# A change to a kernel

A Trainium2 kernel in raw Bass. Each change is traced through the code before it is run; then its result is given, and at the end why.

## The inputs

From the reference program:

~~~python
D_MODEL = 2048
BATCH = 1
SEQ = 256
DEPTH = 4
N_MIXERS = 4
N_SSD = (DEPTH + 3) // 4
N_FOX = (DEPTH + 2) // 4
N_MLA = (DEPTH + 1) // 4
N_S5 = DEPTH // 4
ALPHA = (2.0 * DEPTH) ** 0.25
BETA = (8.0 * DEPTH) ** -0.25
LN_EPS = 1e-5
RMS_EPS = 1e-6
Q_BLOCK = 128
SSD_EXPAND = 2
SSD_D_INNER = SSD_EXPAND * D_MODEL
SSD_HEADDIM = 64
SSD_HEADS = SSD_D_INNER // SSD_HEADDIM
SSD_GROUPS = 8
SSD_STATE = 128
SSD_CONV = 4
SSD_CHUNK = 128
SSD_CONV_DIM = SSD_D_INNER + 2 * SSD_GROUPS * SSD_STATE
SSD_IN_DIM = SSD_D_INNER + SSD_CONV_DIM + SSD_HEADS
DT_PROJ_SCALE = 0.1
FOX_HEADS = 16
FOX_HEAD_DIM = D_MODEL // FOX_HEADS
FOX_WIDTH = FOX_HEADS * FOX_HEAD_DIM
FOX_IN_DIM = 4 * FOX_WIDTH + FOX_HEADS
FGATE_PROJ_SCALE = 0.1
MLA_HEADS = 16
MLA_Q_RANK = 512
MLA_KV_RANK = 512
MLA_NOPE = 128
MLA_ROPE = 64
MLA_V = 128
MLA_WIDTH = MLA_HEADS * MLA_V
MLA_IN_DIM = MLA_Q_RANK + MLA_KV_RANK + MLA_ROPE + MLA_WIDTH
ROPE_BASE = 10000.0
S5_WIDTH = D_MODEL
S5_GROUP = 16
def setup_inputs(seed=0):
    out = dict(first_inputs(seed))
    for name, value in second_inputs(seed + 1).items():
        if name != "x":
            out[name + "_2"] = value
    return out
def setup_inputs(seed=0):
    import zlib
    import numpy as np
    out = dict(_drawn_inputs(seed))
    spreads = {}
    factors = {'ssd_conv_b': 5.59,
     'ssd_norm_w': 8.0,
     'mla_q_norm': 8.0,
     'mla_kv_norm': 8.0,
     's5_lambda_re': 64.0,
     's5_lambda_im': 64.0,
     's5_log_step': 64.0,
     's5_b_re': 64.0,
     's5_b_im': 64.0,
     's5_c_re': 64.0,
     's5_c_im': 64.0,
     's5_d': 6.666,
     's5_w_glu': 2.892,
     's5_b_glu': 8.0,
     'g_mix_2': 3.149,
     'diff_lambda_2': 4.531,
     'diff_subln_2': 5.566,
     'g_cross_2': 8.0,
     'g_mem_2': 8.0,
     'g_ffn_2': 4.094,
     'conv_b_2': 28.654,
     'g_final_2': 7.703}
    for name, (base, spread) in spreads.items():
        noise = np.random.default_rng([zlib.crc32(name.encode()), seed]).standard_normal(out[name].shape)
        drawn = base * np.exp(spread * noise) if base else spread * noise
        out[name] = jnp.asarray(drawn.astype(out[name].dtype))
    for name, factor in factors.items():
        out[name] = (out[name] * factor).astype(out[name].dtype)
    return out
~~~

## The kernel

This version passes the check below. Parts that the changes do not touch are left out, as marked.

~~~python
from contextlib import ExitStack
import numpy as np
import concourse.bass as bass
from concourse import mybir
F32 = mybir.dt.float32
F32R = mybir.dt.float32r
I32 = mybir.dt.int32
ACT = mybir.ActivationFunctionType
ALU = mybir.AluOpType
AX = mybir.AxisListType
P = 128
T = 256
TT = T // P
D = 2048
KC = D // P
N = 512
# ... lines 17 to 19 left out
LEAD = 3
# ... lines 21 to 28 left out
MEM_HEADS = 4
# ... lines 30 to 32 left out
CKV_SLOT = S5_SLOT + 64
MIX_SLOT = CKV_SLOT + 8
CROSS_SLOT = MIX_SLOT + 8 * 12
FFN_SLOT = CROSS_SLOT + 8
SLOTS = FFN_SLOT + 11 * 12
def weight_stream(w):
    stream = np.zeros((SLOTS, P, SLOT), np.float32)
    at = [0]
    def put(*pieces):
        column = 0
        for m, r, k, c, n in pieces:
            kc = max(x[2] for x in pieces)
# ... lines 45 to 153 left out
C_ID, C_TRI, C_TRIQ, C_ONES = 0, 128, 256, 384
# ... lines 155 to 181 left out
    add = np.zeros((16, 512), np.float32)
# ... lines 183 to 191 left out
    con, hot, add = shape_constants()
# ... lines 193 to 224 left out
class At:
    def __init__(self, first, step=0, it=None):
        self.first, self.step, self.it = first, step, it
    def plus(self, k):
        return At(self.first + k, self.step, self.it)
    def half(self):
        assert self.step % 2 == 0
        return At(self.first // 2, self.step // 2, self.it)
    def times(self, k):
        return At(self.first * k, self.step * k, self.it)
    def value(self):
        return self.first if self.it is None else self.it * self.step + self.first
def wait(engine, sem, at, k=0):
    at = at.plus(k) if isinstance(at, At) else At(at + k)
    if at.it is not None:
        assert at.step + at.first > 0
        engine.wait_ge(sem, at.value())
    elif at.first > 0:
        engine.wait_ge(sem, at.first)
class Claims:
# ... lines 245 to 252 left out
    def claim(self, pair):
        if self.it is None:
            self.used[pair] += 1
            return At(self.used[pair] - 1)
        self.local[pair] += 1
        return At(self.used[pair] - self.start * self.step[pair] + self.local[pair] - 1, self.step[pair], self.it)
# ... lines 259 to 261 left out
def program(nc, a, keep):
    def sb(name, shape, dt=F32, within=keep):
        return within.enter_context(nc.sbuf_tensor(name, shape, dt))
    def sem(name):
        return keep.enter_context(nc.semaphore(name))
    acc = sb("acc", [P, TT, D])
    XH = sb("XH", [P, KC, T], F32R)
    XL = sb("XL", [P, KC, T], F32R)
# ... lines 270 to 281 left out
    YH = sb("YH", [P, 4, T], F32R)
    YL = sb("YL", [P, 4, T], F32R)
# ... lines 284 to 290 left out
    ident = con[:, C_ID:C_ID + P]
# ... lines 292 to 296 left out
    with ExitStack() as s:
        src = sb("src", [P, TT, D], within=s)
# ... lines 299 to 326 left out
    with ExitStack() as s:
        nat = sb("nat", [P, 2, TT, N], within=s)
# ... lines 329 to 339 left out
        bias = sb("bias", [P, 384], within=s)
# ... lines 341 to 367 left out
        with ExitStack() as s2:
# ... lines 369 to 374 left out
            memk = sb("memk", [P, MEM_HEADS, T], within=s2)
            memv = small[:, :, :].rearrange("p (t c) n -> p t (c n)", t=TT)
            toep_row = toep[:, :, :].rearrange("p h t -> p (h t)")
            cprob = toep_row[:, 0:D].rearrange("p (h q k) -> p h q k", h=MEM_HEADS, q=TT)
            cprobT = toep_row[:, D:2 * D].rearrange("p (h n) -> p h n", h=MEM_HEADS)
            cmax = sb("cmax", [P, MEM_HEADS, TT], within=s2)
            csum = sb("csum", [P, MEM_HEADS, TT], within=s2)
# ... lines 382 to 416 left out
    banks = keep.enter_context(nc.psum_tensor("banks", [P, 8, N], F32))
    bank = [banks[:, i, :] for i in range(8)]
    pairs = [(bank[0], bank[1]), (bank[2], bank[3])]
# ... lines 420 to 425 left out
    lo_ready = sem("lo_ready")
    slots_used = sem("slots_used")
    free = [sem("pair0_free"), sem("pair1_free")]
# ... lines 429 to 436 left out
    half_done = sem("half_done")
# ... lines 438 to 532 left out
    o5_ready = sem("o5_ready")
    o5h_ready = sem("o5h_ready")
    o5l_ready = sem("o5l_ready")
    gnat_ready = sem("gnat_ready")
    unat2_ready = sem("unat2_ready")
    gT_done = sem("gT_done")
    gconv_ready = sem("gconv_ready")
    gtanh_ready = sem("gtanh_ready")
    uT2_done = sem("uT2_done")
    hidden_ready = sem("hidden_ready")
    fh_ready = sem("fh_ready")
    fl_ready = sem("fl_ready")
    mem_loaded = sem("mem_loaded")
    mix_loaded = sem("mix_loaded")
    bias_done = sem("bias_done")
# ... lines 548 to 553 stand in the diff
    cs_done = sem("cs_done")
    cmax_ready = sem("cmax_ready")
    cprob_ready = sem("cprob_ready")
    cpT_done = sem("cpT_done")
    cpT_ready = sem("cpT_ready")
    cpv_done = sem("cpv_done")
    co_nat = sem("co_nat")
    coT_done = sem("coT_done")
    coh_ready = sem("coh_ready")
    col_ready = sem("col_ready")
    fw_loaded = sem("fw_loaded")
    def slot_width(n):
        i = n.first + n.step * (n.it is not None)
        if i < 4 or i < FOX_SLOT - 16 and (i - 1) % 16 >= 12:
            return SLOT // 2
        r = n.first + n.step - MIX_SLOT
        if not 0 <= r < CROSS_SLOT - MIX_SLOT:
            return SLOT
        return 4 * 384 if r < 8 or (r - 8) % 12 < 8 else 2 * N
    EARLY = {x + LEAD for x in (FOX_SLOT, MLA_SLOT, S5_SLOT, MIX_SLOT, CROSS_SLOT, FFN_SLOT)}
    def split_high(act, n, early=False):
        if n.it is None and (n.first >= SLOTS or (n.first in EARLY and not early)):
            return
        wait(act, raw_loaded[n.first % RAWS], n.half().times(16), 16)
        wait(act, slots_used, n, 1 - PARTS)
        at = slice(0, slot_width(n))
        nc.scalar.activation(WH[:, n.first % PARTS, at], raw[:, n.first % RAWS, at], ACT.Copy).then_inc(hi_ready, 1)
    def split_low(dve, n, early=False):
        if n.it is None and (n.first >= SLOTS or (n.first in EARLY and not early)):
            return
        wait(dve, hi_ready, n, 1)
        at = slice(0, slot_width(n))
        nc.vector.tensor_tensor(WL[:, n.first % PARTS, at], raw[:, n.first % RAWS, at],
                                WH[:, n.first % PARTS, at].bitcast(F32), ALU.subtract).then_inc(lo_ready, 1)
# ... lines 588 to 591 left out
    def low_in_halves(pool, n):
# ... lines 593 to 595 left out
        for lo in (0, half):
            at = slice(lo, lo + half)
            ins = nc.gpsimd.tensor_tensor(WL[:, n % PARTS, at], raw[:, n % RAWS, at],
                                          WH[:, n % PARTS, at].bitcast(F32), ALU.subtract)
        ins.then_inc(lo_ready, 1)
    def products(pe, n, chunks, width, pair, first, last, xh=XH, xl=XL, k0=0, cols=None, done=True, only=None,
                 tts=range(TT)):
        wait(pe, lo_ready, n, 1)
        place = n.first % PARTS
        wh = WH[:, place, 0:chunks * width].rearrange("p (k n) -> p k n", k=chunks)
        wl = WL[:, place, 0:chunks * width].rearrange("p (k n) -> p k n", k=chunks)
        lo, hi = cols or (0, width)
        for k in only or range(chunks):
            for tt in tts:
                out = pairs[pair][tt][:, lo:hi]
                at = slice(tt * P, tt * P + P)
                start, stop = first and k == 0, last and k == chunks - 1
                nc.tensor.matmul(out, xh[:, k0 + k, at], wh[:, k, lo:hi], start=start, stop=False)
                nc.tensor.matmul(out, xh[:, k0 + k, at], wl[:, k, lo:hi], start=False, stop=False)
# ... lines 615 to 620 stand in the diff
        wh = WH[:, place, :].rearrange("p (k n) -> p k n", k=4)
        wl = WL[:, place, :].rearrange("p (k n) -> p k n", k=4)
        for k in ks:
            for c in range(4):
                out = banks[:, 2 * pair + c // 2, (c % 2) * T:(c % 2) * T + T]
                at = slice(c * P, c * P + P)
                start, stop = s == 0 and k == 0 and c % 2 == 0, s == 3 and k == 3 and c % 2 == 1
                nc.tensor.matmul(out, wh[:, k, at], XH[:, 4 * s + k, :], start=start, stop=False)
                nc.tensor.matmul(out, wl[:, k, at], XH[:, 4 * s + k, :], start=False, stop=False)
                ins = nc.tensor.matmul(out, wh[:, k, at], XL[:, 4 * s + k, :], start=False, stop=stop)
        if ks[-1] == 3:
            ins.then_inc(slots_used, 1)
    def out_products_of(pe, claims, n, c, pair, chunks=4, first=0):
        wait(pe, free[pair], claims.claim(pair))
        products(pe, n.plus(c), chunks, N, pair, True, True, YH, YL, k0=first)
    def begin_half(pe, claims, slot, chunks, begun, c, upto):
        if begun[c] == 0 and c % 2 == 0:
# ... lines 638 to 646 stand in the diff
                half_products(pe, At(slot + c), chunks, bank[c][:, :], tt, rest).then_inc(slots_used if tt else half_done, 1)
                if tt == 1 and c == 2 and i is not None:
                    turn_groups(pe, i, source, 0, 2)
        if i is not None:
            turn_groups(pe, i, source, 2, 4)
    def half_products(pe, n, chunks, out, tt, ks):
        wait(pe, lo_ready, n, 1)
        place = n.first % PARTS
        wh = WH[:, place, 0:chunks * N].rearrange("p (k n) -> p k n", k=chunks)
        wl = WL[:, place, 0:chunks * N].rearrange("p (k n) -> p k n", k=chunks)
        at = slice(tt * P, tt * P + P)
        for k in ks:
            nc.tensor.matmul(out, YH[:, k, at], wh[:, k, :], start=k == 0, stop=False)
# ... lines 660 to 666 stand in the diff
            products(pe, n.plus(s), 4, width, pair, s == 0, False, k0=4 * s, tts=(0,), done=False)
        turn_groups(pe, i, source, 4, 6)
        for s in range(2):
            pe.wait_ge(xl_ready, 8 * i + 4 + s + 1)
            products(pe, n.plus(s), 4, width, pair, s == 0, False, k0=4 * s, tts=(1,))
            turn_groups(pe, i, source, 6 + s, 7 + s)
# ... lines 673 to 679 stand in the diff
            dve.wait_ge(half_done, half_count[0])
        else:
            dve.wait_ge(slots_used, slot + c + 1)
        at = acc[:, tt, c * N:c * N + N]
        ins = nc.vector.tensor_tensor(at, at, bank[c][:, :], ALU.add)
        if c % 2:
            ins.then_inc(free[c // 2], 1)
        dve.drain()
        nc.vector.bn_stats(stats[:, tt, c, :], at)
    half_count = [0]
    def add_out(dve, n, c, pair):
        wait(dve, slots_used, n, c + 1)
        for tt in range(TT):
            at = acc[:, tt, c * N:c * N + N]
            ins = nc.vector.tensor_tensor(at, at, pairs[pair][tt][:, :], ALU.add)
        ins.then_inc(free[pair], 1)
    def evacuate(act, dst, pair, n, width=N):
        wait(act, slots_used, n, 1)
        for tt in range(TT):
            ins = nc.scalar.activation(dst[:, tt, 0:width], pairs[pair][tt][:, 0:width], ACT.Copy)
        ins.then_inc(free[pair], 1)
# ... lines 701 to 705 left out
    def narrow_products(pe, n, out):
# ... lines 707 to 714 left out
        ins.then_inc(slots_used, 1)
    def turn_groups(pe, i, source, lo, hi):
        for q in range(lo, hi):
# ... lines 718 to 724 left out
            for k in range(4):
                ins = nc.tensor.transpose(bank[4 + q % 4][:, k * P:k * P + P],
                                          rows_of(source, tt, slice((c + k) * P, (c + k + 1) * P)), ident)
            ins.then_inc(xt_done, 1)
    def turn_high(act, i, lo=0, hi=8):
        for q in range(lo, hi):
            tt, c = q // 4, 4 * (q % 4)
            if i == 5:
                act.wait_ge(slots_used, CKV_SLOT + 2 * (q % 4) + 2)
            act.wait_ge(xt_done, 8 * i + q + 1)
            nc.scalar.activation(XH[:, c:c + 4, tt * P:tt * P + P],
                                 bank[4 + q % 4][:, :].rearrange("p (k t) -> p k t", k=4), ACT.Copy).then_inc(xh_ready, 1)
    def turn_low(dve, i, lo=0, hi=8):
        for q in range(lo, hi):
            tt, c = q // 4, 4 * (q % 4)
            dve.wait_ge(xh_ready, 8 * i + q + 1)
            at = (slice(None), slice(c, c + 4), slice(tt * P, tt * P + P))
            nc.vector.tensor_tensor(XL[at], bank[4 + q % 4][:, :].rearrange("p (k t) -> p k t", k=4),
                                    XH[at].bitcast(F32), ALU.subtract).then_inc(xl_ready, 1)
    def scale_residual(dve):
        for tt in range(TT):
            nc.vector.tensor_scalar(acc[:, tt, :], acc[:, tt, :], ALPHA, None, ALU.mult)
        dve.drain()
    turn_after = {0: 0, 1: 0, 2: 1, 3: 2, 4: 3, 5: 5, 6: 6, 7: 7}
    HALVES = [(tt, slice(h * D // 2, (h + 1) * D // 2)) for tt in range(TT) for h in range(2)]
    def statistics(dve, source, c):
# ... lines 751 to 760 stand in the diff
            add_half(dve, slot, 1, c)
        if i is not None:
            turn_low(dve, i, 0, 2)
        add_half(dve, slot, 1, 3)
        norm(dve, 1)
        if i is not None:
            turn_low(dve, i, 2, 6)
            dve.wait_ge(lo_ready, slot + 3 + LEAD)
            split_low(dve, At(slot + 3 + LEAD))
            turn_low(dve, i, 6, 7)
            split_low(dve, At(slot + 4 + LEAD), True)
            turn_low(dve, i, 7, 8)
    def last_splits(act, slot, i, begun=False):
        if not begun:
            split_high(act, At(slot + LEAD))
        split_high(act, At(slot + 1 + LEAD))
        if i is not None:
            turn_high(act, i, 0, 2)
        split_high(act, At(slot + 2 + LEAD))
        if i is not None:
            turn_high(act, i, 2, 4)
        split_high(act, At(slot + 3 + LEAD))
        if i is not None:
            turn_high(act, i, 4, 6)
            split_high(act, At(slot + 4 + LEAD), True)
            turn_high(act, i, 6, 8)
    def aggregate(dve, tt, of=stats):
# ... lines 788 to 790 left out
    def layer_norm(r):
        def norm(dve, tt):
# ... lines 793 to 807 left out
    def rms_norm(r, source, target):
        def norm(dve, tt, of=stats):
            aggregate(dve, tt, of)
            one = slice(tt, tt + 1)
            nc.vector.tensor_tensor(powin[:, one], mv[:, tt, 0:1], mv[:, tt, 0:1], ALU.mult)
            dve.drain()
            nc.vector.scalar_tensor_tensor(powin[:, one], powin[:, one], RMS_EPS, mv[:, tt, 1:2], ALU.add,
                                           ALU.add).then_inc(pow_asked, 1)
            dve.wait_ge(norm_loaded, norm_count[r])
            dve.wait_ge(pow_done, ask("pow"))
            for t, at in HALVES:
                if t == tt:
                    nc.vector.scalar_tensor_tensor(rows_of(target, tt, at), rows_of(source, tt, at), powout[:, one],
                                                   gain[:, at], ALU.mult, ALU.mult).then_inc(src_ready, 1)
        return norm
# ... lines 823 to 826 left out
    def norm_powers(pool, slot=None, r=None):
        for tt in range(TT):
# ... lines 829 to 844 left out
    def ssd_tensor(pe, claims):
# ... lines 846 to 868 left out
        def group(g, n, first, last):
            if not first:
                turn_out(g.plus(-1))
            wait(pe, free[1], claims.claim(1))
# ... lines 873 to 876 left out
            wait(pe, free[0], claims.claim(0))
# ... lines 878 to 884 left out
            for k in range(6):
                for tt in range(TT):
                    source = natx[:, tt, k * P:k * P + P] if k < 4 else natbc[:, tt, (k - 4) * P:(k - 3) * P]
# ... lines 888 to 896 left out
            nc.tensor.transpose(bank[6][:, 0:P], xc[:, 4, 0:P], ident).then_inc(back_done, 1)
# ... lines 898 to 902 left out
            if first:
                wait(pe, free[1], claims.claim(1))
# ... lines 905 to 919 left out
            if not first and not last:
                wait(pe, free[0], claims.claim(0))
# ... lines 922 to 934 left out
    def ssd_scalar(act):
        def time_steps_one():
# ... lines 937 to 940 left out
            nc.scalar.activation(t3, t2, ACT.Ln, bias=1.0).then_inc(dt_exp, 1)
# ... lines 942 to 946 left out
        def high_out(g):
            wait(act, yt_done, g, 1)
            for k in range(4):
                ins = nc.scalar.activation(YH[:, k, :], bank[6 + k // 2][:, (k % 2) * T:(k % 2) * T + T], ACT.Copy,
                                           scale=nwg(g, k))
            ins.then_inc(yh_ready, 1)
        def exps(g, k):
            wait(act, seg_ready, g.times(4), k + 1)
            nc.scalar.activation(decay[:, k % 2, :, :], decay[:, k % 2, :, :], ACT.Exp).then_inc(decay_ready, 1)
        def group(g, n, first, last):
# ... lines 957 to 967 left out
            nc.scalar.activation(em[:, :, :, :].rearrange("p c e t -> p (c e t)")[:, 0:6 * T],
                                 xc[:, :, :].rearrange("p k t -> p (k t)"), ACT.Tanh, scale=0.5).then_inc(tanh_ready, 1)
# ... lines 970 to 972 left out
            nc.scalar.activation(bnat[:, :], bank[6][:, 0:P], ACT.Copy).then_inc(bnat_ready, 1)
# ... lines 974 to 979 left out
            nc.scalar.activation(tz[:, :, :], natz[:, :, :], ACT.Tanh, scale=0.5).then_inc(nat_ready, 1)
# ... lines 981 to 986 left out
            nc.scalar.activation(state[:, :], bank[5][:, :], ACT.Copy, scale=0.25).then_inc(state_ready, 1)
# ... lines 988 to 1012 left out
        wait(act, slots_used, FOX_SLOT - 4)
# ... lines 1014 to 1019 left out
    def ssd_vector(dve):
        dve.wait_ge(params_loaded, 16 * 5)
        nc.vector.tensor_scalar(hrow[:, :], hrow[:, :], 0.5, None, ALU.mult)
        def time_steps(n):
            wait(dve, slots_used, n, 1)
# ... lines 1025 to 1079 left out
        def weighted(g, k):
            c, half = k // 2, k % 2
            wait(dve, decay_ready, g.times(4), k + 1)
            nc.vector.tensor_tensor(em[:, c, 4 * half:4 * half + 4, :], decay[:, k % 2, :, :],
                                    cbm[:, c:c + 1, :].to_broadcast([P, 4, P]), ALU.mult).then_inc(m_ready, 1)
        def group(g, n, first, last):
# ... lines 1086 to 1127 left out
            flat = xc[:, :, :].rearrange("p k t -> p (k t)")
            nc.vector.scalar_tensor_tensor(flat, em[:, :, :, :].rearrange("p c e t -> p (c e t)")[:, 0:6 * T], 1.0,
                                           flat, ALU.add, ALU.mult).then_inc(x_silu, 1)
# ... lines 1131 to 1141 left out
            nc.vector.tensor_tensor(cbm[:, :, :], bank[7][:, 0:T].rearrange("p (c t) -> p c t", c=TT),
                                    triq.unsqueeze(1).to_broadcast([P, TT, P]), ALU.mult).then_inc(cb_ready, 1)
# ... lines 1144 to 1221 left out
    MLA_HEAD, MIX_HEAD, CROSS_HEAD = 16, 32, 48
# ... lines 1223 to 1225 left out
    SCALE = {"fox": 128.0 ** -0.5, "mla": 192.0 ** -0.5, "diff": 64.0 ** -0.5, "flat": 128.0 ** -0.5}
# ... lines 1227 to 1235 left out
        for j, at in enumerate((0, K_AT[kind])):
# ... lines 1237 to 1275 left out
        for tt in range(TT):
            ins = nc.tensor.transpose(bank[7][:, T + tt * P:T + tt * P + P], yh[:, tt, :], ident)
        ins.then_inc(headT_done, 1)
    def head_to_sbuf(act, m, p, pair, n, kind):
        wait(act, slots_used, n, 1)
        wait(act, head_ready, m, -1)
        for tt in range(TT):
            ins = nc.scalar.activation(nat[:, p, tt, 0:WIDTH[kind]], pairs[pair][tt][:, 0:WIDTH[kind]], ACT.Copy)
        ins.then_inc(free[pair], 1)
        act.drain()
        if kind == "fox":
            nc.scalar.activation(tzh[:, p, :, :], nat[:, p, :, 384:512], ACT.Tanh, scale=0.5).then_inc(head_nat, 1)
        else:
            act.drain().then_inc(head_nat, 1)
    def exponentials(act, m, kind):
        wait(act, logits_ready, m, 1)
        wait(act, probT_done, m)
        for c in range(2 if kind == "diff" else 1):
            for q, lo, keys in ((0, 0, P), (1, P, T)):
                nc.scalar.activation((prob, prob2)[c][:, lo:lo + keys], (logit, logit2)[c][:, lo:lo + keys], ACT.Exp,
                                     bias=nmax[:, c, q:q + 1], accum_out=psum_[:, c, q:q + 1])
        act.drain().then_inc(probs_ready, 1)
    def head_high(act, m, place, kind):
        wait(act, headT_done, m, 1)
        nc.scalar.activation(YH[:, place, :], bank[7][:, T:2 * T], ACT.Copy,
                             scale=subg[:, 0:1] if kind == "diff" else HEAD_SCALE[kind]).then_inc(headh_ready, 1)
    HEAD_SCALE = {"fox": 0.5, "mla": 0.5, "flat": 1.0}
# ... lines 1303 to 1362 left out
        for tt in range(TT):
# ... lines 1364 to 1381 left out
        for tt in range(TT):
            ins = nc.vector.tensor_scalar(yh[:, tt, :], yh[:, tt, :], powout[:, tt:tt + 1], None, ALU.mult)
        ins.then_inc(head_ready, 1)
    def head_low(dve, m, place, kind):
        wait(dve, headh_ready, m, 1)
        nc.vector.scalar_tensor_tensor(YL[:, place, :], bank[7][:, T:2 * T],
                                       subg[:, 0:1] if kind == "diff" else HEAD_SCALE[kind],
                                       YH[:, place, :].bitcast(F32), ALU.mult, ALU.subtract).then_inc(headl_ready, 1)
    def fox_tensor(pe, claims):
# ... lines 1391 to 1399 left out
        def body(m, n, first):
            o = 0
            for h in range(4):
# ... lines 1403 to 1406 left out
                else:
                    wait(pe, free[pair], claims.claim(pair))
# ... lines 1409 to 1437 left out
    def last_heads_tensor(pe, claims, m, kind, slot, i, source, chunks=4, begun=None):
        begun = begun or [0, 0, 0, 0]
# ... lines 1440 to 1457 left out
    def last_heads_scalar(act, m, kind, slot, i, places=4):
# ... lines 1459 to 1464 left out
    def last_heads_vector(dve, m, kind, slot, i, norm, places=4):
# ... lines 1466 to 1476 left out
    def fox_scalar(act):
        def forget_gates():
# ... lines 1479 to 1482 left out
            nc.scalar.activation(f3[:, :], f2[:, :], ACT.Ln, bias=1.0).then_inc(act_done, 1)
# ... lines 1484 to 1507 left out
    def fox_vector(dve):
        def forget_gates(n):
            dve.wait_ge(params_loaded, 16 * 6)
            wait(dve, slots_used, n, 1)
# ... lines 1512 to 1574 left out
    def mla_tensor(pe, claims):
        first_products(pe, claims, At(MLA_SLOT), N, 0, 2, acc)
        wait(pe, free[1], claims.claim(1))
# ... lines 1578 to 1581 left out
        wait(pe, free[1], claims.claim(1))
        products(pe, At(z), 4, N, 1, True, False)
        pe.wait_ge(kpe_rows, 1)
        for tt in range(TT):
# ... lines 1586 to 1599 left out
        for tt in range(TT):
# ... lines 1601 to 1605 left out
        def up_queries(n, pair):
            wait(pe, free[pair], claims.claim(pair))
# ... lines 1608 to 1628 left out
        def body(m, n):
# ... lines 1630 to 1634 left out
            wait(pe, free[1], claims.claim(1))
# ... lines 1636 to 1673 left out
        m, begun = At(MIX_HEAD - 2), [0, 0, 0, 0]
# ... lines 1675 to 1683 left out
    def mla_scalar(act):
        for j in range(2):
# ... lines 1686 to 1688 left out
            if j == 0:
# ... lines 1690 to 1692 left out
                nc.scalar.activation(cossin[:, 0, :, :], ang[:, :, :], ACT.Sin, scale=0.5).then_inc(act_done, 1)
                act.wait_ge(par_loaded, 16)
                nc.scalar.activation(tmp5[:, TMP, :], par5[:, LSTEP, :], ACT.Exp).then_inc(step_ready, 1)
# ... lines 1696 to 1704 left out
        for j in range(2):
            for tt in range(TT):
                act.wait_ge(lat_done, 2 * j + tt + 1)
                nc.scalar.activation(LH[:, 4 * j:4 * j + 4, tt * P:tt * P + P],
                                     bank[4 + 2 * j + tt][:, :].rearrange("p (k t) -> p k t", k=4),
                                     ACT.Copy).then_inc(lath_ready, 1)
        def first_body(m):
# ... lines 1712 to 1718 left out
            nc.scalar.activation(tz4, z4, ACT.Tanh, scale=0.5).then_inc(nat_ready, 1)
# ... lines 1720 to 1728 left out
        def body(m, n):
# ... lines 1730 to 1746 left out
            nc.scalar.activation(tz4, z4, ACT.Tanh, scale=0.5).then_inc(nat_ready, 1)
# ... lines 1748 to 1759 left out
        nc.scalar.activation(tmp5[:, SINH, :], tmp5[:, THETA, :], ACT.Sin, scale=0.5).then_inc(sines_ready, 1)
# ... lines 1761 to 1775 left out
    def mla_vector(dve):
# ... lines 1777 to 1781 left out
        for tt in range(TT):
# ... lines 1783 to 1799 left out
        nc.vector.reciprocal(tmp5[:, TMP2, :], tmp5[:, CRE, :]).then_inc(norm5_ready, 1)
        dve.wait_ge(slots_used, MLA_SLOT + 9)
# ... lines 1802 to 1821 left out
        for j in range(2):
            for tt in range(TT):
                dve.wait_ge(lath_ready, 2 * j + tt + 1)
                at = (slice(None), slice(4 * j, 4 * j + 4), slice(tt * P, tt * P + P))
                nc.vector.tensor_tensor(LL[at], bank[4 + 2 * j + tt][:, :].rearrange("p (k t) -> p k t", k=4),
                                        LH[at].bitcast(F32), ALU.subtract).then_inc(latl_ready, 1)
        dve.wait_ge(kpeT_done, 1)
        nc.vector.tensor_copy(kpeT[:, :], bank[4][0:64, 0:T]).then_inc(rope_ready, 1)
        def turn_queries(m, p):
            wait(dve, head_nat, m, 1)
            wait(dve, qkT_done, m)
            rotate(nat[:, p, :, :], 128, qpe).then_inc(rope_ready, 1)
# ... lines 1834 to 1927 left out
    def s5_tensor(pe, claims):
        def across(i, ks=range(4)):
            pair, s = BLOCK5[i]
            if s == 0 and ks[0] == 0:
                wait(pe, free[pair], claims.claim(pair))
# ... lines 1933 to 2001 left out
        def gate(j, i, pair):
            wait(pe, free[pair], claims.claim(pair))
# ... lines 2004 to 2021 left out
    def s5_scalar(act):
        n = S5_SLOT
        def trig(c):
# ... lines 2025 to 2030 left out
            nc.scalar.activation(trig5[:, 0, :], trig5[:, 0, :], ACT.Sin, scale=-TWO_PI_SAFE,
                                 bias=halfpi[:, 0:1]).then_inc(trig_ready, 1)
# ... lines 2033 to 2063 left out
        def highs(q):
            nc.scalar.activation(XH[:, 4 * q:4 * q + 4, :], uy5[:, 4 * q:4 * q + 4, :], ACT.Copy).then_inc(y5h_ready, 1)
        def keep_z(b):
            act.wait_ge(slots_used, n + 16 + 4 * b + 4)
            pair = b % 2
            nc.scalar.activation(z5[:, 4 * b:4 * b + 4, :].rearrange("p c t -> p (c t)"),
                                 banks[:, 2 * pair:2 * pair + 2, :].rearrange("p b n -> p (b n)"),
                                 ACT.Copy).then_inc(free[pair], 1)
# ... lines 2072 to 2074 left out
        act.wait_ge(slots_used, n + 4)
# ... lines 2076 to 2081 left out
        stack(0, (2, 4), range(16)).then_inc(free[0], 1)
        for c in range(CHUNKS5):
            if c == 14:
                act.wait_ge(slots_used, n + 32)
# ... lines 2086 to 2093 left out
            if 2 <= c < 8:
                if c % 2 == 0:
                    act.wait_ge(slots_used, n + 4 * b + 4)
                    stack(b, (0, 4), range(8))
                else:
                    stack(b, (0, 4), range(8, 16)).then_inc(free[b % 2], 1)
# ... lines 2100 to 2121 left out
        def glu(j, pair, last):
            nc.scalar.activation(tz5[:, :, :], z5[:, 4 * j:4 * j + 4, :], ACT.Tanh, scale=0.5).then_inc(ztanh_ready, 1)
            act.wait_ge(slots_used, n + last + 1)
# ... lines 2125 to 2127 left out
            ins.then_inc(free[pair], 1)
            act.drain().then_inc(gtanh5_ready, 1)
        def high_gated(j, last):
            act.wait_ge(o5_ready, j + 1)
            if last:
                act.wait_ge(slots_used, n + last)
            nc.scalar.activation(YH[:, :, :], q5[:, :, :], ACT.Copy).then_inc(o5h_ready, 1)
# ... lines 2135 to 2157 left out
    def s5_vector(dve):
# ... lines 2159 to 2163 left out
        flat = q4.rearrange("p a t -> p (a t)")
# ... lines 2165 to 2229 left out
        def lows(q):
            dve.wait_ge(y5h_ready, q + 1)
            at = (slice(None), slice(4 * q, 4 * q + 4), slice(None))
            nc.vector.tensor_tensor(XL[at], uy5[at], XH[at].bitcast(F32), ALU.subtract).then_inc(y5l_ready, 1)
# ... lines 2234 to 2271 left out
        def low_gated(j):
            dve.wait_ge(o5h_ready, j + 1)
            nc.vector.tensor_tensor(YL[:, :, :], q5[:, :, :], YH[:, :, :].bitcast(F32), ALU.subtract).then_inc(o5l_ready, 1)
# ... lines 2275 to 2303 left out
        slot = CKV_SLOT - 4
# ... lines 2305 to 2373 left out
    def s5_pool(pool):
# ... lines 2375 to 2384 left out
        for c in range(CHUNKS5):
# ... lines 2386 to 2399 left out
            nc.gpsimd.tensor_copy(ring5[:, :, 1:64], co5[:, R4, four].unsqueeze(2).to_broadcast([P, 4, 63])).then_inc(ring_ready, 1)
    POWERS_BEFORE_MIX = SSD_GROUPS + 2 * 3 + 1 + 2 * 3
    def memory_tensor(pe, claims):
        for j in range(2):
            wait(pe, free[j], claims.claim(j))
# ... lines 2405 to 2408 left out
        wait(pe, free[1], claims.claim(1))
# ... lines 2410 to 2416 left out
    def memory_scalar(act):
# ... lines 2418 to 2421 left out
        nc.scalar.activation(lam[:, 2:4], lam[:, 2:4], ACT.Exp).then_inc(act_done, 1)
# ... lines 2423 to 2430 left out
        ins.then_inc(free[1], 1)
        act.drain().then_inc(kT_ready, 1)
    def memory_vector(dve):
# ... lines 2434 to 2441 left out
        nc.vector.tensor_reduce(lam[:, 2:4], lprod[:, :, :], axis=AX.X, op=ALU.add).then_inc(act_asked, 1)
        residual(dve, 1)
        split_low(dve, At(CKV_SLOT + 2 + LEAD))
        for tt in range(TT):
# ... lines 2446 to 2453 left out
    def memory_pool(pool):
        rows = a["mem"].rearrange("(t p) d -> p t d", p=P)
        pool.wait_ge(state_made, CHUNKS5)
        for tt in range(TT):
# ... lines 2458 to 2463 left out
        def store_rows(quarters):
            for q in quarters:
                pool.dma_start(rvec_dram[8 * q:8 * q + 8, :, :].rearrange("p h i -> h p i"),
                               rvec[:, :].unsqueeze(1).to_broadcast([MIX_HEADS, 8, N])).then_inc(rvec_stored, 16)
        store_rows((0,))
        pool.wait_ge(slots_used, S5_SLOT + 48)
        store_rows((1,))
        pool.wait_ge(slots_used, S5_SLOT + 50)
# ... lines 2472 to 2474 left out
        pool.wait_ge(slots_used, S5_SLOT + 54)
# ... lines 2476 to 2486 left out
        for i in range(4):
            if i:
                pool.wait_ge(slots_used, CKV_SLOT - 4 + i)
# ... lines 2490 to 2496 left out
        for i in range(5, 8):
            pool.wait_ge(slots_used, CKV_SLOT - 2 + i)
# ... lines 2499 to 2501 left out
    def mix_tensor(pe, claims):
        def body(m, n, kind, before, first):
            for h in range(2):
# ... lines 2505 to 2507 left out
                wait(pe, free[h], claims.claim(h))
                one, two = not (first and h == 0), not first
                was = kind if h else before
                for s in range(4):
                    for part in ((0, 1), (2, 3)) if s == 0 else (range(4),):
                        products(pe, n.plus(4 * h + s), 4, 384, h, s == 0, s == 3, k0=4 * s, done=part[-1] == 3,
                                 only=part)
# ... lines 2515 to 2537 left out
        last_heads_tensor(pe, claims, CROSS_HEAD - 1, "flat", CROSS_SLOT - 4, 6, src, 2)
# ... lines 2539 to 2559 left out
    def mix_vector(dve):
# ... lines 2561 to 2580 left out
                        head_output(dve, m.plus(h - 1), 1 - h, was, None)
            if not first:
                for c in range(4):
                    if c < 3:
                        split_low(dve, n.plus(8 + c + LEAD))
                    add_out(dve, n.plus(8), c, c % 2)
        body(At(MIX_HEAD), At(MIX_SLOT), "diff", "diff", True)
        with dve.Fori(1, 3) as it:
            body(At(MIX_HEAD, 2, it), At(MIX_SLOT - 4, 12, it), "diff", "diff", False)
        body(At(MIX_HEAD + 6), At(MIX_SLOT + 32), "flat", "diff", False)
        with dve.Fori(4, 8) as it:
            body(At(MIX_HEAD, 2, it), At(MIX_SLOT - 4, 12, it), "flat", "flat", False)
        asked["pow"] += 6
        last_heads_vector(dve, CROSS_HEAD - 1, "flat", CROSS_SLOT - 4, 6, rms_norm(7, acc, src), 2)
    def mix_pool(pool):
# ... lines 2596 to 2692 stand in the diff
            for k in range(4):
                for tt in range(TT):
                    ins = nc.tensor.transpose(bank[b + k // 2][:, (k % 2) * T + tt * P:(k % 2) * T + tt * P + P],
                                              source[:, tt, k * P:k * P + P], ident)
            return ins
        def turn_up(i):
            wait(pe, unat2_ready, i, 1)
            turn_block(natu, 6).then_inc(uT2_done, 1)
        def body(i, n, first):
            if first:
                first_products(pe, claims, n, N, 0, 7, src)
            else:
                wait(pe, free[0], claims.claim(0))
                for s in range(4):
                    products(pe, n.plus(s), 4, N, 0, s == 0, s == 3, k0=4 * s)
# ... lines 2708 to 2714 left out
            else:
                wait(pe, free[1], claims.claim(1))
# ... lines 2717 to 2720 left out
            if not first:
                for c in range(1, 4):
                    out_products_of(pe, claims, n.plus(4), c, 1 - c % 2)
                wait(pe, free[1], claims.claim(1))
# ... lines 2725 to 2735 left out
    def ffn_scalar(act):
        def high(i):
            wait(act, hidden_ready, i, 1)
            nc.scalar.activation(YH[:, :, :], hh[:, :, :], ACT.Copy).then_inc(fh_ready, 1)
        def body(i, n, first):
# ... lines 2741 to 2753 left out
            nc.scalar.activation(tg[:, :, :], gc[:, :, :], ACT.Tanh, scale=0.5).then_inc(gtanh_ready, 1)
# ... lines 2755 to 2764 left out
    def ffn_vector(dve):
# ... lines 2766 to 2773 left out
        def low(i):
            wait(dve, fh_ready, i, 1)
            nc.vector.tensor_tensor(YL[:, :, :], hh[:, :, :], YH[:, :, :].bitcast(F32), ALU.subtract).then_inc(fl_ready, 1)
# ... lines 2777 to 2822 left out
    def _(sp):
        def load_x(tt):
            sp.dma_start(acc[:, tt, :], a["x"][tt * P:tt * P + P, :]).then_inc(x_loaded[tt], 16)
# ... lines 2826 to 2840 left out
        for tt in range(TT):
            sp.wait_ge(src_ready, 32 + 2 * tt + 2)
            sp.dma_start(a["y"][tt * P:tt * P + P, :], src[:, tt, :]).then_inc(out_stored, 16)
        sp.wait_ge(out_stored, 32)
    @block.gpsimd
    def _(pool):
        pool.dma_start(ident, a["con"][:, C_ID:C_ID + P]).then_inc(ident_loaded, 16)
# ... lines 2848 to 2936 left out
        claims = Claims()
# ... lines 2938 to 2951 left out
    ins = {f"in_{k}": np.ascontiguousarray(v) for k, v in data.items()}
# ... lines 2953 to 2958 left out
~~~

## The check

Each version is built for the chip and then run in the instruction-level simulator with its race detector on. The run must end, and the outputs must be finite and agree with the reference within bounds. A version can fail by a data race, a semaphore race, a deadlock, NaN or inf, wrong values, a read of memory that it has not written, or a refusal by the build. The simulator fills memory that was never written with NaN and refuses most reads of bytes that still belong to an earlier tile.

## Change 1, to the kernel above

~~~diff
--- before.py
+++ after.py
@@ -548,6 +548,7 @@
     kv_nat = sem("kv_nat")
     kT_done = sem("kT_done")
     kT_ready = sem("kT_ready")
+    cq_half = sem("cq_half")
     cq_nat = sem("cq_nat")
     cqT_done = sem("cqT_done")
     cqT_ready = sem("cqT_ready")
@@ -615,6 +616,7 @@
                 ins = nc.tensor.matmul(out, xl[:, k0 + k, at], wh[:, k, lo:hi], start=False, stop=stop)
         if done:
             ins.then_inc(slots_used, 1)
+        return ins
     def products_across(pe, n, pair, s, ks=range(4)):
         wait(pe, lo_ready, n, 1)
         place = n.first % PARTS
@@ -638,9 +640,11 @@
             wait(pe, free[c // 2], claims.claim(c // 2))
         half_products(pe, At(slot + c), chunks, bank[c][:, :], 0, range(begun[c], upto))
         begun[c] = upto
-    def last_products(pe, claims, slot, i, source, chunks=4, begun=(0, 0, 0, 0)):
+    def last_products(pe, claims, slot, i, source, chunks=4, begun=(0, 0, 0, 0), beside=None):
         for tt in range(TT):
             for c in range(4):
+                if beside is not None:
+                    beside(tt, c)
                 if c % 2 == 0 and (tt or not begun[c]):
                     wait(pe, free[c // 2], claims.claim(c // 2))
                 rest = range(0 if tt else begun[c], chunks)
@@ -660,7 +664,7 @@
             nc.tensor.matmul(out, YH[:, k, at], wl[:, k, :], start=False, stop=False)
             ins = nc.tensor.matmul(out, YL[:, k, at], wh[:, k, :], start=False, stop=k == chunks - 1)
         return ins
-    def first_products(pe, claims, n, width, pair, i, source):
+    def first_products(pe, claims, n, width, pair, i, source, ends=True):
         wait(pe, free[pair], claims.claim(pair))
         for s in range(2):
             pe.wait_ge(xl_ready, 8 * i + s + 1)
@@ -673,7 +677,8 @@
         pe.wait_ge(xl_ready, 8 * i + 7)
         products(pe, n.plus(2), 4, width, pair, False, False, k0=8)
         pe.wait_ge(xl_ready, 8 * i + 8)
-        products(pe, n.plus(3), 4, width, pair, False, True, k0=12)
+        if ends:
+            products(pe, n.plus(3), 4, width, pair, False, True, k0=12)
     def add_half(dve, slot, tt, c):
         if tt == 0:
             half_count[0] += 1
@@ -751,10 +756,12 @@
         dve.drain()
         for tt in range(TT):
             nc.vector.bn_stats(stats[:, tt, c, :], source[:, tt, c * N:c * N + N])
-    def last_out(dve, slot, i, norm, begun=False):
+    def last_out(dve, slot, i, norm, begun=False, beside=None):
         if not begun:
             split_low(dve, At(slot + LEAD))
         for c in range(4):
+            if beside is not None:
+                beside(c)
             add_half(dve, slot, 0, c)
         norm(dve, 0)
         for c in range(3):
@@ -2596,97 +2603,154 @@
         with pool.Fori(1, 7) as it:
             power(pool, At(POWERS_BEFORE_MIX, 1, it))
         served_pool[0] += 6
-    CROSS_BANKS = (6, 7, 4, 5)
     HEADS = range(MEM_HEADS)
+    def score_bank(tt, b):
+        return bank[4 + 2 * tt + 1 - b]
+    def column_bank(tt):
+        return bank[4 + 2 * tt]
+    def value_bank(tt):
+        return bank[4 + 2 * tt + 1]
     def cross_tensor(pe, claims):
-        first_products(pe, claims, At(CROSS_SLOT), N, 0, 6, src)
-        pe.wait_ge(kT_ready, 1)
-        pe.wait_ge(cq_nat, 1)
-        for h in HEADS:
-            for tt in range(TT):
-                ins = nc.tensor.transpose(bank[4 + h // 2][:, (h % 2) * T + tt * P:(h % 2) * T + tt * P + P],
-                                          nat[:, 0, tt, h * P:h * P + P], ident)
-        ins.then_inc(cqT_done, 1)
         qT = nat[:, 1, :, :].rearrange("p t (h n) -> p (t h) n", n=T)
-        pe.wait_ge(cqT_ready, 1)
-        for h in HEADS:
-            for tt in range(TT):
-                ins = nc.tensor.matmul(bank[CROSS_BANKS[h]][:, tt * T:tt * T + T], qT[:, h, tt * P:tt * P + P],
-                                       memk[:, h, :], start=True, stop=True)
+        def turn_query(tt):
+            pe.wait_ge(cq_nat, tt + 1)
+            for h in HEADS:
+                ins = nc.tensor.transpose(column_bank(tt)[:, h * P:h * P + P], nat[:, 0, tt, h * P:h * P + P], ident)
+            ins.then_inc(cqT_done, 1)
+        def scores_of(tt, b):
+            pe.wait_ge(cqT_ready, tt + 1)
+            for x in range(2):
+                h = 2 * b + x
+                ins = nc.tensor.matmul(score_bank(tt, b)[:, x * T:x * T + T], qT[:, h, tt * P:tt * P + P], memk[:, h, :],
+                                       start=True, stop=True)
             ins.then_inc(cs_done, 1)
-        for h in HEADS:
-            pe.wait_ge(cprob_ready, h + 1)
-            for kc in range(TT):
-                for tt in range(TT):
-                    ins = nc.tensor.transpose(bank[CROSS_BANKS[h]][:, kc * T + tt * P:kc * T + tt * P + P],
-                                              cprob[:, h, tt, kc * P:kc * P + P], ident)
+        def turn_weights(tt, b):
+            pe.wait_ge(cprob_ready, 2 * tt + b + 1)
+            for x in range(2):
+                for kc in range(TT):
+                    ins = nc.tensor.transpose(score_bank(tt, b)[:, x * T + kc * P:x * T + kc * P + P],
+                                              cprob[:, 2 * b + x, tt, kc * P:kc * P + P], ident)
             ins.then_inc(cpT_done, 1)
-        wait(pe, free[1], claims.claim(1))
-        for h in HEADS:
-            pe.wait_ge(cpT_ready, h + 1)
-            for tt in range(TT):
+        def values_of(tt):
+            pe.wait_ge(cpT_ready, 2 * tt + 2)
+            for h in HEADS:
                 for kc in range(TT):
-                    ins = nc.tensor.matmul(pairs[1][tt][:, h * P:h * P + P],
+                    ins = nc.tensor.matmul(value_bank(tt)[:, h * P:h * P + P],
                                            cprobT[:, h, kc * T + tt * P:kc * T + tt * P + P],
                                            memv[:, kc, h * P:h * P + P], start=kc == 0, stop=kc == 1)
-        ins.then_inc(cpv_done, 1)
-        pe.wait_ge(co_nat, 1)
-        for h in HEADS:
-            for tt in range(TT):
-                ins = nc.tensor.transpose(bank[4 + h // 2][:, (h % 2) * T + tt * P:(h % 2) * T + tt * P + P],
-                                          nat[:, 0, tt, h * P:h * P + P], ident)
-        ins.then_inc(coT_done, 1)
+            ins.then_inc(cpv_done, 1)
+        def turn_heads(tt):
+            pe.wait_ge(co_nat, tt + 1)
+            for h in HEADS:
+                ins = nc.tensor.transpose(column_bank(tt)[:, h * P:h * P + P], nat[:, 0, tt, h * P:h * P + P], ident)
+            ins.then_inc(coT_done, 1)
+        def second_half(tt, c):
+            if (tt, c) == (0, 1):
+                values_of(1)
+            if (tt, c) == (0, 2):
+                turn_heads(1)
+            if (tt, c) == (1, 0):
+                pe.wait_ge(col_ready, 2)
+        n = At(CROSS_SLOT)
+        first_products(pe, claims, n, N, 0, 6, src, ends=False)
+        products(pe, n.plus(3), 4, N, 0, False, True, k0=12, tts=(0,), done=False).then_inc(cq_half, 1)
+        products(pe, n.plus(3), 4, N, 0, False, True, k0=12, tts=(1,), done=False, only=(0, 1))
+        turn_query(0)
+        products(pe, n.plus(3), 4, N, 0, False, True, k0=12, tts=(1,), only=(2, 3))
+        pe.wait_ge(kT_ready, 1)
+        for b in range(2):
+            scores_of(0, b)
+        turn_query(1)
+        for b in range(2):
+            turn_weights(0, b)
+        for b in range(2):
+            scores_of(1, b)
+        values_of(0)
+        turn_heads(0)
+        for b in range(2):
+            turn_weights(1, b)
         pe.wait_ge(col_ready, 1)
-        last_products(pe, claims, CROSS_SLOT + 4, 7, src)
+        last_products(pe, claims, CROSS_SLOT + 4, 7, src, beside=second_half)
     def cross_scalar(act):
-        for s in range(4):
+        for s in range(3):
             split_high(act, At(CROSS_SLOT + s + LEAD))
-        evacuate(act, nat[:, 0, :, :], 0, At(CROSS_SLOT + 3))
+        act.wait_ge(cq_half, 1)
+        nc.scalar.activation(nat[:, 0, 0, :], bank[0][:, :], ACT.Copy)
         act.drain().then_inc(cq_nat, 1)
-        for h in HEADS:
-            act.wait_ge(cmax_ready, h + 1)
-            for tt in range(TT):
-                ins = nc.scalar.activation(cprob[:, h, tt, :], bank[CROSS_BANKS[h]][:, tt * T:tt * T + T], ACT.Exp,
-                                           scale=SCALE["flat"], bias=cmax[:, h, tt:tt + 1],
-                                           accum_out=csum[:, h, tt:tt + 1])
-            act.drain().then_inc(cprob_ready, 1)
+        act.wait_ge(slots_used, CROSS_SLOT + 4)
+        nc.scalar.activation(nat[:, 0, 1, :], bank[1][:, :], ACT.Copy).then_inc(free[0], 1)
+        act.drain().then_inc(cq_nat, 1)
+        for tt in range(TT):
+            for b in range(2):
+                act.wait_ge(cmax_ready, 2 * tt + b + 1)
+                for x in range(2):
+                    h = 2 * b + x
+                    nc.scalar.activation(cprob[:, h, tt, :], score_bank(tt, b)[:, x * T:x * T + T], ACT.Exp,
+                                         scale=SCALE["flat"], bias=cmax[:, h, tt:tt + 1], accum_out=csum[:, h, tt:tt + 1])
+                act.drain().then_inc(cprob_ready, 1)
         act.wait_ge(coT_done, 1)
+        nc.scalar.activation(YH[:, :, 0:P], column_bank(0).rearrange("p (h t) -> p h t", h=4), ACT.Copy).then_inc(coh_ready, 1)
+        split_high(act, At(CROSS_SLOT + 3 + LEAD))
+        split_high(act, At(CROSS_SLOT + 4 + LEAD))
+        act.wait_ge(coT_done, 2)
+        nc.scalar.activation(YH[:, :, P:T], column_bank(1).rearrange("p (h t) -> p h t", h=4), ACT.Copy).then_inc(coh_ready, 1)
+        last_splits(act, CROSS_SLOT + 4, 7, True)
+    def cross_vector(dve):
+        qT = nat[:, 1, :, :].rearrange("p t (h n) -> p (t h) n", n=T)
+        def query_columns(tt):
+            dve.wait_ge(cqT_done, tt + 1)
+            nc.vector.tensor_copy(qT[:, :, tt * P:tt * P + P],
+                                  column_bank(tt).rearrange("p (h n) -> p h n", h=4)).then_inc(cqT_ready, 1)
+        def maxima(tt, b):
+            dve.wait_ge(cs_done, 2 * tt + b + 1)
+            at = cmax[:, 2 * b:2 * b + 2, tt:tt + 1]
+            nc.vector.tensor_reduce(at, score_bank(tt, b).rearrange("p (x k) -> p x k", x=2), axis=AX.X, op=ALU.max,
+                                    negate=True)
+            dve.drain()
+            nc.vector.tensor_scalar(at, at, SCALE["flat"], None, ALU.mult).then_inc(cmax_ready, 1)
+        def weight_columns(tt, b):
+            dve.wait_ge(cpT_done, 2 * tt + b + 1)
+            for x in range(2):
+                ins = nc.vector.tensor_copy(
+                    cprobT[:, 2 * b + x, :].rearrange("p (k t) -> p k t", k=TT)[:, :, tt * P:tt * P + P],
+                    score_bank(tt, b)[:, x * T:x * T + T].rearrange("p (k t) -> p k t", k=TT))
+            ins.then_inc(cpT_ready, 1)
+        def scaled(tt):
+            dve.wait_ge(cpv_done, tt + 1)
+            nc.vector.tensor_tensor(nat[:, 0, tt, :].rearrange("p (h n) -> p h n", n=P),
+                                    value_bank(tt).rearrange("p (h n) -> p h n", n=P),
+                                    csum[:, :, tt:tt + 1].to_broadcast([P, MEM_HEADS, P]), ALU.mult).then_inc(co_nat, 1)
+        def low_columns(tt):
+            dve.wait_ge(coh_ready, tt + 1)
+            at = slice(tt * P, tt * P + P)
+            nc.vector.tensor_tensor(YL[:, :, at], column_bank(tt).rearrange("p (h t) -> p h t", h=4),
+                                    YH[:, :, at].bitcast(F32), ALU.subtract).then_inc(col_ready, 1)
+        def second_half(c):
+            if c == 1:
+                scaled(1)
+                split_low(dve, At(CROSS_SLOT + 4 + LEAD))
+            if c == 2:
+                low_columns(1)
+        for s in range(3):
+            split_low(dve, At(CROSS_SLOT + s + LEAD))
+        query_columns(0)
         for b in range(2):
-            nc.scalar.activation(YH[:, 2 * b:2 * b + 2, :].rearrange("p h t -> p (h t)"), bank[4 + b][:, :], ACT.Copy)
-        act.drain().then_inc(coh_ready, 1)
-        last_splits(act, CROSS_SLOT + 4, 7)
-    def cross_vector(dve):
-        for s in range(4):
-            split_low(dve, At(CROSS_SLOT + s + LEAD))
-        dve.wait_ge(cqT_done, 1)
-        qT = nat[:, 1, :, :].rearrange("p t (h n) -> p (t h n)", n=T)
+            maxima(0, b)
+        query_columns(1)
         for b in range(2):
-            ins = nc.vector.tensor_copy(qT[:, b * N:b * N + N], bank[4 + b][:, :])
-        dve.drain().then_inc(cqT_ready, 1)
-        for h in HEADS:
-            dve.wait_ge(cs_done, h + 1)
-            nc.vector.tensor_reduce(cmax[:, h, :], bank[CROSS_BANKS[h]][:, :].rearrange("p (t k) -> p t k", t=TT),
-                                    axis=AX.X, op=ALU.max, negate=True)
-            dve.drain()
-            nc.vector.tensor_scalar(cmax[:, h, :], cmax[:, h, :], SCALE["flat"], None, ALU.mult).then_inc(cmax_ready, 1)
-        for h in HEADS:
-            dve.wait_ge(cpT_done, h + 1)
-            nc.vector.tensor_copy(cprobT[:, h, :], bank[CROSS_BANKS[h]][:, :]).then_inc(cpT_ready, 1)
-        nc.vector.reciprocal(csum[:, :, :], csum[:, :, :])
+            weight_columns(0, b)
+        nc.vector.reciprocal(csum[:, :, 0:1], csum[:, :, 0:1])
         dve.drain()
-        dve.wait_ge(cpv_done, 1)
-        for tt in range(TT):
-            ins = nc.vector.tensor_tensor(nat[:, 0, tt, :].rearrange("p (h n) -> p h n", n=P),
-                                          pairs[1][tt][:, :].rearrange("p (h n) -> p h n", n=P),
-                                          csum[:, :, tt:tt + 1].to_broadcast([P, MEM_HEADS, P]), ALU.mult)
-        ins.then_inc(free[1], 1)
-        dve.drain().then_inc(co_nat, 1)
-        dve.wait_ge(coh_ready, 1)
         for b in range(2):
-            nc.vector.tensor_tensor(YL[:, 2 * b:2 * b + 2, :].rearrange("p h t -> p (h t)"), bank[4 + b][:, :],
-                                    YH[:, 2 * b:2 * b + 2, :].bitcast(F32).rearrange("p h t -> p (h t)"), ALU.subtract)
-        dve.drain().then_inc(col_ready, 1)
-        last_out(dve, CROSS_SLOT + 4, 7, rms_norm(8, acc, src))
+            maxima(1, b)
+        scaled(0)
+        low_columns(0)
+        for b in range(2):
+            weight_columns(1, b)
+        nc.vector.reciprocal(csum[:, :, 1:2], csum[:, :, 1:2])
+        dve.drain()
+        split_low(dve, At(CROSS_SLOT + 3 + LEAD))
+        last_out(dve, CROSS_SLOT + 4, 7, rms_norm(8, acc, src), True, beside=second_half)
     FF_BLOCKS = DFF // N
     def ffn_tensor(pe, claims):
         def turn_block(source, b):
~~~

### Trace

1. Hunks in order.
 - New semaphore `cq_half`.
 - `products` returns its last matmul.
 - `last_products` gains `beside(tt, c)`, called before each half output.
 - `first_products` gains `ends`, which can drop the fourth slot.
 - `last_out` gains `beside(c)`.
 - The cross section is rewritten per token tile `tt`. Apart from the output product it touches, among others, banks 0, 1 and 4 to 7, `nat[:, 0]`, `nat[:, 1]` (as qT), `cmax`, `csum`, `cprob`, `cprobT`, `YH`, `YL`, and the semaphores cq_nat, cqT_*, cs_done, cmax_ready, cprob_ready, cpT_*, cpv_done, co_nat, coT_done, coh_ready and col_ready. One claim and one release of `free[1]` disappear, and the splits of CROSS_SLOT+6 and +7 move.

2. Query product. `ends=False` still executes the wait `8 * i + 8` on xl_ready, then slot CROSS+3 is done in three calls. For tt 0, k is 0..3 with `stop` at k=3, and cq_half rises on that matmul. For tt 1, `only=(0, 1)` has no stop; after turn_query(0), `only=(2, 3)` stops at k=3 and raises slots_used once. `first` is False throughout, so no start flag clears a bank. Does the transpose in between disturb the open group? It writes bank 4 and the group is in bank 1; the Trainium skill's PSUM page confines the cleared zero region to one bank. ACT reads bank 0 while PE writes bank 1: no collision.

3. nat and free. ACT writes `nat[:, 0, 0, :]` after cq_half and `nat[:, 0, 1, :]` after slots_used CROSS+4; the second raises free[0] once, matching the single claim in first_products. For pair 1, the removed `claim(1)` goes with the removed `then_inc(free[1], 1)`, since values now live in banks 5 and 7. Balanced.

4. Bank map. score_bank(0,0)=5, (0,1)=4, (1,0)=7, (1,1)=6; column banks are 4 and 6; value banks are 5 and 7. PE writes in order:
 - bank 4 (turn_query 0): the old readers are closed by xl_ready 56.
 - bank 5 (scores 0,0): same wait.
 - bank 4 (scores 0,1): query_columns(0) read it; `cqT_ready, tt + 1` = 1 covers it.
 - bank 6 (turn_query 1): xl_ready.
 - banks 5, 4 (turn_weights 0): cprob_ready 1, 2 follow ACT's exps, which follow the DVE maxima through cmax_ready.
 - bank 7 (scores 1,0): xl_ready; bank 6 (scores 1,1): cqT_ready 2.
 - bank 5 (values 0) and bank 4 (turn_heads 0): cpT_ready 2 follows both weight copies.
 - banks 7, 6 (turn_weights 1): cprob_ready 3, 4.
 - bank 7 (values 1), bank 6 (turn_heads 1): cpT_ready 4.
 - banks 4 and up again by turn_groups at tt 1, c 2: col_ready 2 and co_nat 2 have been waited for, and low_columns follows ACT's YH copy.
 Every rewrite has its reader closed.

5. Layouts. qT has four rows of 256; query_columns fills `tt * P:tt * P + P` of each head from `(h n)` of 128. Transposed weights stand at `x * T + kc * P`. weight_columns places them at kc*256+tt*128 of head 2b+x, exactly what values_of reads (`kc * T + tt * P`). `YH[:, :, 0:P]` takes heads as chunks, matching half_products.

6. Does the engine order lock up? DVE: query_columns(0), maxima(0,·), query_columns(1), weight_columns(0,·), maxima(1,·), scaled(0), low_columns(0), weight_columns(1,·). PE: turn_query(0), scores(0,·), turn_query(1), turn_weights(0,·), scores(1,·), values(0), turn_heads(0), turn_weights(1,·), col_ready 1.
 - query_columns(1) needs cqT_done 2, issued before turn_weights(0).
 - maxima(1,1) needs cs_done 4, before values(0).
 - scaled(0) needs cpv_done 1; turn_heads(0) needs co_nat 1.
 - low_columns(0) needs coh_ready 1. ACT gives that after cprob_ready 4 and coT_done 1; cmax_ready 4 already precedes scaled(0).
 No cycle.

7. The interleaved output part. PE (0,0) uses lo_ready CROSS+5, from the third DVE split. DVE adds half 1 and at c=1 runs scaled(1), which needs cpv_done 2. PE issues that at (0,1) after cpT_ready 4, raised before last_out. split_low(CROSS+7) needs hi_ready CROSS+8. ACT splits +6 and +7 after coT_done 1; the place of +7 was released with slot CROSS+3 if PARTS is 4. PARTS is in a part left out, but the passing order also needs four output slots resident before the first is released. PE (0,2) runs turn_heads(1) on co_nat 2; ACT then copies YH's second half; DVE at c=2 does low_columns(1). PE (0,3) needs lo_ready CROSS+8, already raised at c=1. PE (1,0) waits col_ready 2. It flows.

8. Split counts. ACT: s=0 is CROSS+3, which is in EARLY and skipped; then +4, +5, +6, +7. `last_splits(..., True)` skips `slot + LEAD` = CROSS+7 and starts at +8. DVE mirrors this with begun True. Could a pool low split of +8 raise lo_ready before DVE's +7? `split_high` of +8 waits for slots_used CROSS+5, which follows the tt 0 product of slot CROSS+7, which needs lo_ready CROSS+8. Ordered.

9. csum and cmax. The reciprocal on `csum[:, :, 0:1]` follows cpT_done 2, hence both exps of tt 0. scaled(0) may read element 0 of each pair while ACT writes element 1. Is that a race? The bytes are disjoint. A strided footprint is likely not treated as one interval.

10. Same-engine hazards: tensor_reduce to tensor_scalar has `dve.drain()`; both reciprocals are followed by a drain; accum_out is covered by `act.drain()`. YH, YL and qT signals sit on the producing instruction, which fires on completion.

11. Operands. DVE instructions take at most one PSUM tensor; PE outputs fit one bank. The reduce output `cmax[:, 2 * b:2 * b + 2, tt:tt + 1]` is [128,2,1] against an input reduced to [128,2]; the element counts agree, though how strict the builder is about the trailing 1 is not printed.

12. Waiters elsewhere on cpv_done, coT_done or col_ready, such as loads into the FFN buffers, would stand in parts left out; nothing printed has one.

13. Forecast: the accesses close. The riskiest is the reuse of banks 4 to 7 under last_products, closed by `pe.wait_ge(col_ready, 2)` and co_nat 2. Remaining doubt: the reduce's output shape and unseen waiters. A pass is expected.

Verdict before the run: it passes the check (chance of passing: 83 in 100).

### Result

The version passed the check. It also gave the right result on a Trainium2 chip.

## Why change 1 passed

A near version failed with a data race:

~~~text
PsumBankConflict: PSUM bank conflict (core 0): PE WRITE(banks) and the earlier DVE READ(banks) both use PSUM bank 2, partitions 0-31, and nothing orders them: the earlier instruction is DVE instruction #2681 and engine PE is only synchronized with DVE instructions through #2680.
Prior Instruction I-6693 : DVE TensorTensor wait:S[half_done]>=19 out=[dt.float32@acc_set+1024:[[4096, 128], [1, 512]]] in=[dt.float32@acc_set+1024:[[4096, 128], [1, 512]], dt.float32@banks_set+1024:[[4096, 128], [1, 512]]] op=AluOpType.add 
[cut]
~~~

From that version to this one:

~~~diff
--- before.py
+++ after.py
@@ -2749,5 +2749,5 @@
             weight_columns(1, b)
         nc.vector.reciprocal(csum[:, :, 1:2], csum[:, :, 1:2])
-        dve.drain().then_inc(free[1], 1)
+        dve.drain()
         split_low(dve, At(CROSS_SLOT + 3 + LEAD))
         last_out(dve, CROSS_SLOT + 4, 7, rms_norm(8, acc, src), True, beside=second_half)
~~~

The balance of `free[1]` could most easily have broken. Values no longer use banks 2 and 3, so the edit removes `wait(pe, free[1], claims.claim(1))` and must also remove its release, `ins.then_inc(free[1], 1)`. This version ends that stretch with a bare `dve.drain()`.

The near version kept `dve.drain().then_inc(free[1], 1)` with no claim to use it, leaving `free[1]` one ahead. In `last_products`, the wait at tt 1, c 2 should need the release made by `add_half` of tt 0, c 3. The spare increment meets it one release early, so PE can rewrite bank 2 while DVE still reads it.

The message fits: the prior instruction is an add from `banks_set+1024` (bank 2) into `acc_set+1024`, which is tt 0, c 2. PE is synchronized only through #2680. That is likely the subtract of `low_columns(1)`, the DVE instruction that the code issues just before that add, whose `col_ready` PE awaits at (1, 0). The PE write is not named; likely it is the tt 1, c 2 product.

The rule comes from the code: each claim's wait value counts the earlier claims of its pair, one release expected for each. The PSUM skill page adds that two engines in one bank and quadrant must be kept apart.

The trace in hindsight. Step 3 decided it: one release for the free[0] claim, and the free[1] claim leaving with its increment.

Step 7 is false where it says "from the third DVE split": `lo_ready` CROSS+5 belongs to slot CROSS+4, which is the second trip (s=1). The first trip, CROSS+3, is in `EARLY` and skipped, and the third raises CROSS+6. The conclusion stands.

Steps 7 and 8 assume PARTS is 4, in lines left out; step 12 rests on unseen lines too. Step 13 ranks banks 4 to 7 as riskiest, while the near version broke in bank 2.

The pass settles step 11's doubt about the reduce output's shape and step 12's about other waiters, for this build and simulator.

To carry over. When a change moves work off a buffer guarded by counted claims and releases, check that each removed claim takes exactly one release with it: a surplus increment lets a later wait pass one release early.
